# A change to a kernel

A Trainium2 kernel in raw Bass. Each change is traced through the code before it is run; then its result is given, and at the end why.

## The inputs

From the reference program:

~~~python
D_MODEL = 1024
BATCH = 1
SEQ = 256
DEPTH = 2
CTX_LEN = 256
GRID_W = 64
Q_BLOCK = 128
ROPE_BASE = 10000.0
NEG_INF = -1e30
EPS = 1e-6
N_ADA = 6
MLA_HEADS = 4
MLA_NOPE = 64
MLA_ROPE = 32
MLA_V = 64
MLA_Q_RANK = 256
MLA_KV_RANK = 128
MLA_SCALE = (MLA_NOPE + MLA_ROPE) ** -0.5
DIFF_HEADS = 4
DIFF_QK = 32
DIFF_V = 2 * DIFF_QK
DIFF_SCALE = DIFF_QK ** -0.5
WIN_HEADS = 4
WIN_KV_HEADS = 2
WIN_GROUP = WIN_HEADS // WIN_KV_HEADS
WIN_DIM = 64
WINDOW = 128
WIN_SCALE = WIN_DIM ** -0.5
NA_HEADS = 4
NA_DIM = 64
NA_ROWS = 8
NA_COLS = 16
NA_SCALE = NA_DIM ** -0.5
FFN_HIDDEN = 4 * D_MODEL
N_BRANCH = 4
BRANCH_WIDTHS = (MLA_HEADS * MLA_V, DIFF_HEADS * DIFF_V, WIN_HEADS * WIN_DIM, NA_HEADS * NA_DIM)
MIX_WIDTH = sum(BRANCH_WIDTHS)
IN_WIDTH = sum(IN_SPLITS)
kernel_name = 'hybrid_gated_mixer_dit_block'
_drawn_inputs = setup_inputs
def setup_inputs(seed: int = 0) -> dict:
    key = jax.random.key(seed)
    ks = jax.random.split(key, 24)
    D = D_MODEL
    def nrm(k, shape, scale):
        return scale * jax.random.normal(k, shape, jnp.float32)
    return {
        'x': nrm(ks[0], (BATCH, SEQ, D), 1.0),
        'c': nrm(ks[1], (BATCH, D), 1.0),
        'ctx': nrm(ks[2], (BATCH, CTX_LEN, D), 1.0),
        'c_ctx': nrm(ks[3], (D,), 1.0),
        'w_ada': nrm(ks[4], (DEPTH, D, N_ADA * D), 0.5 * D ** -0.5),
        'b_ada': nrm(ks[5], (DEPTH, N_ADA * D), 0.02),
        'norm_mix': 1.0 + nrm(ks[6], (DEPTH, D), 0.02),
        'norm_ffn': 1.0 + nrm(ks[7], (DEPTH, D), 0.02),
        'w_in': nrm(ks[8], (DEPTH, D, IN_WIDTH), D ** -0.5),
        'mla_q_norm': 1.0 + nrm(ks[9], (DEPTH, MLA_Q_RANK), 0.02),
        'mla_kv_norm': 1.0 + nrm(ks[10], (DEPTH, MLA_KV_RANK), 0.02),
        'w_uq': nrm(ks[11], (DEPTH, MLA_Q_RANK, MLA_HEADS * (MLA_NOPE + MLA_ROPE)), MLA_Q_RANK ** -0.5),
        'w_ukv': nrm(ks[12], (DEPTH, MLA_KV_RANK, MLA_HEADS * (MLA_NOPE + MLA_V)), MLA_KV_RANK ** -0.5),
        'diff_lambda': nrm(ks[13], (DEPTH, 4, DIFF_QK), 0.1),
        'diff_subln': 1.0 + nrm(ks[14], (DEPTH, DIFF_V), 0.02),
        'win_sink': nrm(ks[15], (DEPTH, WIN_HEADS), 0.5),
        'na_rpb': nrm(ks[16], (DEPTH, NA_HEADS, 2 * NA_ROWS - 1, 2 * NA_COLS - 1), 0.1),
        'w_gate': nrm(ks[17], (DEPTH, D, N_BRANCH * D), D ** -0.5),
        'b_gate': nrm(ks[18], (DEPTH, N_BRANCH * D), 0.02),
        'w_branch': nrm(ks[19], (DEPTH, MIX_WIDTH, D), (MIX_WIDTH // N_BRANCH) ** -0.5),
        'w_out': nrm(ks[20], (DEPTH, D, D), D ** -0.5),
        'w_ff1': nrm(ks[21], (DEPTH, D, FFN_HIDDEN), D ** -0.5),
        'w_ff2': nrm(ks[22], (DEPTH, FFN_HIDDEN, D), FFN_HIDDEN ** -0.5),
        'final_norm': 1.0 + nrm(ks[23], (D,), 0.02),
    }
def setup_inputs(seed=0):
    import zlib
    import numpy as np
    out = dict(_drawn_inputs(seed))
    spreads = {}
    factors = {'norm_mix': 8.0,
     'norm_ffn': 4.439,
     'mla_q_norm': 8.0,
     'mla_kv_norm': 8.0,
     'diff_lambda': 8.0,
     'diff_subln': 8.0,
     'win_sink': 8.0,
     'na_rpb': 8.0,
     'b_gate': 8.0,
     'final_norm': 2.868}
    for name, (base, spread) in spreads.items():
        noise = np.random.default_rng([zlib.crc32(name.encode()), seed]).standard_normal(out[name].shape)
        drawn = base * np.exp(spread * noise) if base else spread * noise
        out[name] = jnp.asarray(drawn.astype(out[name].dtype))
    for name, factor in factors.items():
        out[name] = (out[name] * factor).astype(out[name].dtype)
    return out
~~~

## The kernel

This version passes the check below. Parts that the changes do not touch are left out, as marked.

~~~python
from contextlib import ExitStack
import numpy as np
import concourse.bass as bass
from concourse import mybir
F32 = mybir.dt.float32
F32R = mybir.dt.float32r
ALU = mybir.AluOpType
ACT = mybir.ActivationFunctionType
AX_X = mybir.AxisListType.X
P = 128
D = 1024
KD = D // P
CTX = 256
LAT = 256
TOK = CTX + LAT
DEPTH = 2
FFN = 4 * D
EPS = 1e-6
MASKED = -1e30
HEADS = 4
NA_SCALE = WIN_SCALE = 64 ** -0.5
DIFF_SCALE = 32 ** -0.5
MLA_SCALE = 96 ** -0.5
GRID_W = 64
RPB_PAD = 127
RPB_ROW = GRID_W * RPB_PAD
LAMBDA_INIT = [0.8 - 0.6 * float(np.exp(-0.3 * layer)) for layer in range(DEPTH)]
C_CQ, C_CKV, C_DQ, C_DK, C_DV = 0, 256, 416, 672, 928
C_WQ, C_WKV, C_NQ, C_NK, C_NV = 1184, 1440, 1696, 1952, 2208
V_MLA, V_DIFF, V_NA, V_WIN, V_WIDTH = 0, 256, 512, 768, 896
_PAR = [("norm_mix", KD), ("norm_ffn", KD), ("b_ada", 48), ("q_norm", 2), ("kv_norm", 1),
        ("subln", 1), ("b_gate", 32), ("lam", 128), ("sink", HEADS)]
PAR_LAYER = sum(w for _, w in _PAR)
PAR_WIDTH = DEPTH * PAR_LAYER + KD
def par_at(layer, name):
    off = layer * PAR_LAYER
    for n, w in _PAR:
        if n == name:
            return off, off + w
        off += w
    raise KeyError(name)
_CON = [("ident", P), ("ones", P), ("head_ones", 2), ("rot64", P), ("rot32", P),
        ("cos64", LAT), ("sin64", LAT), ("cos32", LAT), ("sin32", LAT),
        ("band", 2 * LAT), ("near", 2 * LAT)]
CON_WIDTH = sum(w for _, w in _CON)
def con_at(name):
    off = 0
    for n, w in _CON:
        if n == name:
            return off, off + w
        off += w
    raise KeyError(name)
def constants():
    c = {"ident": np.eye(P), "ones": np.ones((P, P)), "head_ones": np.kron(np.eye(2), np.ones((64, 1)))}
    for dim in (64, 32):
# ... lines 56 to 67 left out
        c[f"cos{dim}"] = np.tile(np.cos(ang), (P // dim, 1))
        c[f"sin{dim}"] = np.tile(np.sin(ang), (P // dim, 1))
# ... lines 70 to 79 left out
SLOTS = 4
RING = 5
ATTN_RING = 3
QUARTERS = 4
HID = FFN // QUARTERS // P
PAIRS = HEADS // 2
ADA_BATCHES = [(0, 0, 8), (0, 8, 16), (1, 0, 24)]
ADA_ROWS = 4 * max(n for _, _, n in ADA_BATCHES)
def items_of(layer):
    parts = ("lat", "ctx") if layer < DEPTH - 1 else ("lat",)
    def pairs(kind, which, part):
        return [(kind, p, part, t) for p in which for t in range(2)]
# ... lines 92 to 103 left out
FF_ORDER = [("f1", 0), ("f1", 1), ("f2", 0), ("f1", 2), ("f2", 1), ("f1", 3), ("f2", 2), ("f2", 3)]
def ada_blocks(batch):
    layer, first, n = ADA_BATCHES[batch]
    return [(batch, layer, first + i, i) for i in range(n)]
def units_of(layer):
    out = [("a", *b) for b in ada_blocks(0)] if layer == 0 else []
    out += ["cq", "ckv", "nq", "nk", "nv", "wq", "wkv", "dq", "dk", "dv", "uq", "ukv"]
    if layer == 0:
        out += [("a", *b) for n in (1, 2) for b in ada_blocks(n)]
    for m in range(KD):
        out += [("g", m, 0), ("g", m, 1), ("b", m)]
    out += [("o", i) for i in range(4)]
    for kind, q in FF_ORDER:
        out += [(kind, q, i) for i in range(4)]
    return out
# ... lines 119 to 145 left out
    for kind, q in FF_ORDER:
        out += [((kind, q, m), a if kind == "f1" else v) for m in range(KD)]
    return out
UNITS = [(layer, u) for layer in range(DEPTH) for u in units_of(layer)]
UNIT_AT = {key: i for i, key in enumerate(UNITS)}
GROUPS = [((layer, n), e) for layer in range(DEPTH) for n, e in groups_of(layer)] + [
    ((DEPTH, "n1"), "dve"), ((DEPTH, "n1b"), "dve")]
GROUP_AT = {key: i for i, (key, _) in enumerate(GROUPS)}
ROPES = ["rwq0", "rwq1", "rwk", "rkr", "rdq0", "rdq1", "rdk0", "rdk1", "ruq0", "ruq1", "ruq2", "ruq3"]
def emptied(g):
    engine = GROUPS[g][1]
    return engine, sum(e == engine for _, e in GROUPS[:g + 1])
EMPTIED = [emptied(g) for g in range(len(GROUPS))]
def bank_of(g):
    inside = [isinstance(n, tuple) and n[0] in ("T", "PV") for (_, n), _ in GROUPS[:g + 1]]
    banks = [i % ATTN_RING if x else i % RING for i, x in enumerate(inside)]
    before = [i for i in range(g) if banks[i] == banks[g]]
    return banks[g], before[-1] if before else None
BANK_OF = [bank_of(g) for g in range(len(GROUPS))]
def slices_of(kind):
    if kind == "uq":
        return [(0, 384)], (2, 384)
    if kind == "ukv":
        return [(0, 512)], (1, 512)
    if kind == "ckv":
        return [(0, 128), (64, 96)], (KD, 160)
    if kind[0] == "b":
        return [(0, 128)], (KD, 128)
    return [(0, 128), (128, 128)], (KD, 256)
SLICES = [(u, i) for u, (_, kind) in enumerate(UNITS) for i in range(len(slices_of(kind)[0]))]
SLICE_AT = {key: n for n, key in enumerate(SLICES)}
LOW_BY = ["pool" if UNITS[u][1][0] == "a" and u >= UNIT_AT[0, "ukv"] + 3 and i == 1 else "dve" for u, i in SLICES]
def low_count(n):
    return sum(e == LOW_BY[n] for e in LOW_BY[:n + 1])
def last_group(n):
    u, i = SLICES[n]
    layer, kind = UNITS[u]
    if isinstance(kind, str):
        both = {"cq": ("cq0", "cq1"), "ckv": ("ckv", "kr"), "nq": ("nq0", "nq1"), "nk": ("nk0", "nk1"),
                "nv": ("nv3", "nv3"), "wq": ("wq0", "wq1"), "wkv": ("wkv3", "wkv3"), "dq": ("dq0", "dq1"),
                "dk": ("dk0", "dk1"), "dv": ("dv3", "dv3"), "uq": ("uq3",), "ukv": ("uv3",)}
        return GROUP_AT[layer, both[kind][i]]
    if kind[0] == "a":
# ... lines 189 to 196 left out
FIRST_SQUARES = {5: (0, 1, 2), 6: (3, 4, 5), 7: (6, 7)}
ADA_UNITS = [u for u, (_, kind) in enumerate(UNITS) if kind[0] == "a"]
def tokens_of(layer):
    first = 0 if layer < DEPTH - 1 else CTX
    return first, TOK - first
def block_program(nc, xT, c2, con_in, par_in, rpb, w_ada, w_in, w_uq, w_ukv, w_gate, w_branch, w_out,
                  w_ff1, w_ff2, out):
    base = -(-nc.sbuf_base // 64) * 64
    at = [base]
    def place(size):
        here = at[0]
        at[0] += -(-size // 64) * 64
        return here
    def sb(name, shape, dtype=F32, offset=None):
        size = 4 * int(np.prod(shape[1:]))
        return nc.alloc_sbuf_tensor_at(name, shape, dtype, offset=place(size) if offset is None else offset)
# ... lines 213 to 216 left out
    par = sb("par", [P, PAR_WIDTH])
    raw = sb("raw", [P, SLOTS, 1024])
    w_hi = sb("w_hi", [P, SLOTS, 1024], F32R)
    w_lo = sb("w_lo", [P, SLOTS, 1024], F32R)
    scratch = sb("scratch", [P, 4, TOK])
    square_sum = sb("square_sum", [P, TOK])
# ... lines 223 to 258 left out
    y_lo = sb("y_lo", [P, KD, TOK], F32R, offset=qp_at + 16384)
    hid_hi = [sb("hid_hi0", [P, HID, TOK], F32R, offset=kv_at), sb("hid_hi1", [P, HID, TOK], F32R, offset=qp_at)]
    hid_lo = [sb("hid_lo0", [P, HID, TOK], F32R, offset=kv_at + 16384),
              sb("hid_lo1", [P, HID, TOK], F32R, offset=qp_at + 16384)]
    out_sb = sb("out_sb", [P, KD, LAT], offset=qp_at)
    latent = mq
    def cc(name, lo=0, hi=None):
        a, b = con_at(name)
        return con[:, a + lo:(b if hi is None else a + hi)]
    def pp(layer, name, i=None):
        a, b = par_at(layer, name)
        return par[:, a:b] if i is None else par[:, a + i:a + i + 1]
    NEG_LAM, SUBLN, LAM_SUM, LAM_EXP, NEG_SINK = 0, 1, 2, 4, 8
    def head_out(kind, h):
        return {"na": nq, "win": wq, "diff": dq, "mla": mq}[kind][:, h // 2, :]
    BRANCH_TILES = [head_out("mla", 0), head_out("mla", 2), head_out("diff", 0), head_out("diff", 2),
                    head_out("win", 0), head_out("win", 2), head_out("na", 0), head_out("na", 2)]
    with ExitStack() as ctx:
        ps = ctx.enter_context(nc.psum_tensor("ps", [P, RING + 2, 512], F32))
        ada_ps = ctx.enter_context(nc.psum_tensor("ada_ps", [P, 512], F32))
        scores = [ps[:, RING:RING + 2, :], ps[:, ATTN_RING:ATTN_RING + 2, :]]
        def sem(name):
            return ctx.enter_context(nc.semaphore(name))
        raw_landed = [sem(f"raw_landed{i}") for i in range(SLOTS)]
        bias_landed = sem("bias_landed")
        x_landed = sem("x_landed")
        c_landed = sem("c_landed")
        small_landed = sem("small_landed")
        stored = sem("stored")
        w_hi_done = sem("w_hi_done")
        w_lo_by_dve = sem("w_lo_by_dve")
        w_lo_by_pool = sem("w_lo_by_pool")
        group_done = sem("group_done")
        by_act = sem("by_act")
# ... lines 293 to 333 left out
        def wait_group(eng, layer, name):
            eng.wait_ge(group_done, GROUP_AT[layer, name] + 1)
        def wait_emptied(eng, layer, name):
            engine, n = EMPTIED[GROUP_AT[layer, name]]
            eng.wait_ge(by_act if engine == "act" else by_dve, n)
        def bank(layer, name):
            return ps[:, BANK_OF[GROUP_AT[layer, name]][0], :]
        def slice_view(tensor, n):
            u, i = SLICES[n]
            slices, (k, _) = slices_of(UNITS[u][1])
            w = slices[i][1]
            return tensor[:, n % SLOTS, :k * w].rearrange("p (k c) -> p k c", k=k)
        def wait_low(eng, n):
            eng.wait_ge(w_lo_by_pool if LOW_BY[n] == "pool" else w_lo_by_dve, low_count(n))
        def wait_slot(eng, n):
            if n < SLOTS:
                return
            g = last_group(n - SLOTS)
            if g is None:
                eng.wait_ge(ada_done, ADA_UNITS.index(SLICES[n - SLOTS][0]) + 1)
            else:
                eng.wait_ge(group_done, g + 1)
        def cuts_after(u):
            mine = [SLICE_AT[u, i] + SLOTS for i in range(len(slices_of(UNITS[u][1])[0]))]
            return [n for n in mine if n < len(SLICES)]
        n_items = [len(items_of(layer)) for layer in range(DEPTH)]
        item_base = [sum(n_items[:layer]) for layer in range(DEPTH + 1)]
        norms = [(layer, n) for layer in range(DEPTH) for n in ("n1", "n2")] + [(DEPTH, "n1")]
        def norm_at(layer, n):
            return norms.index((layer, n))
        def norm_tokens(layer, n):
            if layer == DEPTH:
                return CTX, LAT
            return (0, TOK) if n == "n1" else tokens_of(layer)
        RSTD_AT = {(layer, n): 4 * layer + i + 1 for layer in range(DEPTH) for i, n in enumerate(("n1", "cs", "ds", "n2"))}
        RSTD_AT[DEPTH, "n1"] = 4 * DEPTH + 1
        DIAG_AT = {(layer, n): 5 * layer + i + 1 for layer in range(DEPTH) for i, n in enumerate(("n1", "cs", "ds0", "ds1", "n2"))}
        DIAG_AT[DEPTH, "n1"] = 5 * DEPTH + 1
        def parts_of(n):
            return [(0, 0, CTX), (1, CTX, TOK)] if n == TOK else [(1, 0, n)]
        def query_count(layer, j):
            return sum(it[0] != "mla" for prev in range(layer) for it in items_of(prev)) + sum(
                it[0] != "mla" for it in items_of(layer)[:j + 1])
        block = ctx.enter_context(nc.Block())
        def load_bias(eng, layer, pair):
            for t in range(2):
                for half in range(2):
                    r = 2 * t + half
                    for i in range(2):
                        start = rpb[layer, 2 * pair + i, 7 - r:8 - r, 63:64]
                        src = bass.AP(tensor=start.tensor, offset=start.offset,
                                      ap=[[RPB_PAD - 1, 64], [RPB_ROW, 4], [1, 64]])
                        dst = bias[64 * half:64 * half + 64, i, t, :].rearrange("p (w c) -> p w c", w=4)
                        eng.dma_start(dst, src).then_inc(bias_landed, 16)
        @block.sync
        def _(sp):
            def load(n):
                u, i = SLICES[n]
                layer, kind = UNITS[u]
                if n >= SLOTS:
                    sp.wait_ge(w_hi_done, n - SLOTS + 1)
                    wait_low(sp, n - SLOTS)
                first, width = slices_of(kind)[0][i]
                if kind == "uq":
                    src, c0 = w_uq[layer], 0
                elif kind == "ukv":
                    src, c0 = w_ukv[layer], 0
                elif isinstance(kind, str):
                    src = w_in[layer]
                    c0 = {"cq": C_CQ, "ckv": C_CKV, "nq": C_NQ, "nk": C_NK, "nv": C_NV, "wq": C_WQ,
                          "wkv": C_WKV, "dq": C_DQ, "dk": C_DK, "dv": C_DV}[kind]
                elif kind[0] == "a":
                    src, c0 = w_ada[kind[2]], kind[3] * 256
                elif kind[0] == "g":
                    src, c0 = w_gate[layer], (2 * kind[2] + i) * D + kind[1] * P - first
                elif kind[0] == "b":
                    src, c0 = w_branch[layer], kind[1] * P
                elif kind[0] == "o":
                    src, c0 = w_out[layer], kind[1] * 256
                elif kind[0] == "f1":
                    src, c0 = w_ff1[layer], kind[1] * HID * P + kind[2] * 256
                else:
                    r0 = kind[1] * HID * P
                    src, c0 = w_ff2[layer][r0:r0 + HID * P], kind[2] * 256
                src = src[:, c0 + first:c0 + first + width].rearrange("(k p) c -> p k c", p=P)
                sp.dma_start(slice_view(raw, n), src).then_inc(raw_landed[n % SLOTS], 16)
            sp.dma_start(cvec[:], c2).then_inc(c_landed, 16)
            for n in range(SLOTS):
                load(n)
            sp.dma_start(par[:], par_in).then_inc(small_landed, 16)
            sp.dma_start(con[:], con_in).then_inc(small_landed, 16)
            for n in range(SLOTS, len(SLICES)):
                if n == 2 * SLOTS:
                    sp.dma_start(x[:], xT).then_inc(x_landed, 16)
                if n == 4 * SLOTS:
                    load_bias(sp, 0, 0)
                load(n)
            for m in range(KD):
                sp.wait_ge(out_ready, m + 1)
                sp.dma_start(out[m * P:(m + 1) * P, :], out_sb[:, m, :]).then_inc(stored, 16)
            sp.wait_ge(stored, 16 * KD)
        @block.tensor
        def _(pe):
            def begin(layer, name):
                here, before = BANK_OF[GROUP_AT[layer, name]]
                if before is not None:
                    engine, n = EMPTIED[before]
                    pe.wait_ge(by_act if engine == "act" else by_dve, n)
                return ps[:, here, :]
            def have_slice(n):
                pe.wait_ge(w_hi_done, n + 1)
                wait_low(pe, n)
                return slice_view(w_hi, n), slice_view(w_lo, n)
            def have_both(u):
                n = SLICE_AT[u, 0]
                assert n % 2 == 0
                have_slice(n)
                have_slice(n + 1)
                return [w[:, n % SLOTS:n % SLOTS + 2, :].rearrange("p s (k c) -> p k s c", k=KD) for w in (w_hi, w_lo)]
            def product3(dst, lhs, rhs, first, last):
                (lh, ll), (rh, rl) = lhs, rhs
                pe.matmul(dst, lh, rh, start=first, stop=False)
                pe.matmul(dst, lh, rl, start=False, stop=False)
                return pe.matmul(dst, ll, rh, start=False, stop=last)
            def weights_by_tokens(layer, name, n, c0, width, acts, first, ready=None):
                dst = begin(layer, name)[:width, 0:TOK - first]
                hi, lo = have_slice(n)
                kt = hi.shape[1]
                for k in range(kt):
                    if ready is not None:
                        pe.wait_ge(ready[0], ready[1] + k + 1)
                    mm = product3(dst, (hi[:, k, c0:c0 + width], lo[:, k, c0:c0 + width]),
                                  (acts[0][:, k, first:TOK], acts[1][:, k, first:TOK]), k == 0, k == kt - 1)
                mm.then_inc(group_done, 1)
            def two_while_arriving(layer, names, u, acts, first, hi_ready, lo_ready, before):
                dst = [begin(layer, name)[:, 0:TOK - first] for name in names]
                parts = [have_slice(SLICE_AT[u, i]) for i in range(2)]
                for k in range(KD):
                    pe.wait_ge(hi_ready, before + k + 1)
                    for i in range(2):
                        for w in parts[i]:
                            pe.matmul(dst[i], w[:, k], acts[0][:, k, first:TOK], start=(k == 0 and w is parts[i][0]), stop=False)
                    pe.wait_ge(lo_ready, before + k + 1)
                    for i in range(2):
                        mm = pe.matmul(dst[i], parts[i][0][:, k], acts[1][:, k, first:TOK], start=False, stop=(k == KD - 1))
                        if k == KD - 1:
                            mm.then_inc(group_done, 1)
            def tokens_by_weights(layer, name, t, cols, kt, acts, k0=0):
                dst = begin(layer, name)
                for k in range(kt):
                    rh, rl = cols(0, k), cols(1, k)
                    width = int(np.prod(rh.shape[1:]))
                    tt = slice(t * P, (t + 1) * P)
                    mm = product3(dst[:, 0:width], (acts[0][:, k0 + k, tt], acts[1][:, k0 + k, tt]), (rh, rl),
                                  k == 0, k == kt - 1)
                mm.then_inc(group_done, 1)
            def sums_of_squares(layer, name):
                t0, n = norm_tokens(layer, name)
                dst = begin(layer, name)
                pe.wait_ge(square_added, (KD - 2) * (norm_at(layer, name) + 1))
                for t in range(n // P):
                    pe.matmul(dst[:, t:t + 1], square_sum[:, t * P:(t + 1) * P], cc("ones", 0, 1),
                              start=(t == 0), stop=False, skip_group_check=True)
                pe.wait_ge(squares_ready, KD * (norm_at(layer, name) + 1))
                for t in range(n // P):
                    mm = pe.matmul(dst[:, t:t + 1], scratch[:, (KD - 1) % 4, t * P:(t + 1) * P], cc("ones", 0, 1),
                                   start=False, stop=(t == n // P - 1), skip_group_check=True)
                mm.then_inc(group_done, 1)
            def spread(layer, name, key, blocks, b0=0):
                pe.wait_ge(diag_ready, DIAG_AT[layer, key])
                dst = begin(layer, name)
                pe.matmul(dst[:, 0:blocks * P], cc("ones"), diag[:, b0:b0 + blocks, :].rearrange("p a b -> p (a b)"),
                          start=True, stop=True).then_inc(group_done, 1)
            def ada_block(u):
                _, batch, _, _, i = UNITS[u][1]
                size = ADA_BATCHES[batch][2]
                hi, lo = have_both(u)
                at_ = ADA_ROWS - 4 - 4 * i
                if batch and i == 0:
                    pe.wait_ge(ada_rows_ready, batch)
                for k in range(KD):
                    for w in (hi, lo):
                        mm = pe.matmul(ada_ps[0:4 * size, 0:256], silu_parts[:, k, at_:at_ + 4 * size], w[:, k],
                                       start=(i == 0 and k == 0 and w is hi),
                                       stop=(i == size - 1 and k == KD - 1 and w is lo), skip_group_check=True)
                mm.then_inc(ada_done, 1)
            def ada_turn(batch):
                rows = 4 * ADA_BATCHES[batch][2]
                pe.wait_ge(ada_rows_ready, batch + 1)
                dst = begin(0, ("at", batch))
                for half in range(2):
                    mm = pe.transpose(dst[:, half * P:half * P + rows], ada_rows[0:rows, batch % 2, half * P:(half + 1) * P],
                                      cc("ident", 0, rows)[0:rows])
                mm.then_inc(group_done, 1)
            def rotate(layer, name, src, rows, dim):
                dst = begin(layer, name)
                pe.matmul(dst[rows, 0:LAT], cc(f"rot{dim}")[rows, rows], src[rows, CTX:TOK],
                          start=True, stop=True).then_inc(group_done, 1)
            pe.wait_ge(silu_ready, 1)
            for u in ADA_UNITS[:ADA_BATCHES[0][2]]:
                ada_block(u)
            pe.wait_ge(small_landed, 32)
            for layer in range(DEPTH):
                t0, nt = tokens_of(layer)
                block_at = {name: UNIT_AT[layer, name] for name in units_of(layer)}
                part = {name: [SLICE_AT[u, i] for i in range(len(slices_of(UNITS[u][1])[0]))] for name, u in block_at.items()}
                h = (h_hi, h_lo)
                full = slice(0, P)
# ... lines 542 to 601 left out
                for hd in range(HEADS):
                    weights_by_tokens(layer, f"uk{hd}", part["ukv"][0], hd * P, 64, ckvn, 0)
                one = have_slice(part["ukv"][0])
                for t in range(4):
                    tokens_by_weights(layer, f"uv{t}", t, lambda low, k: one[low][:, k].rearrange(
# ... lines 607 to 613 left out
                def score_item(j):
# ... lines 615 to 630 left out
                    for lane in range(2):
                        if kind == "diff":
                            qa, ka = diff_q[:, 2 * (which % 2) + lane, :], dk[:, which // 2, 0:nkeys]
                        elif kind == "mla":
                            hd = 2 * which + lane
                            qa, ka = mq[0:96, hd, col:col + P], mk[0:96, hd, 0:nkeys]
# ... lines 637 to 641 left out
                def turn_item(j):
                    kind, which, part_, t = items[j]
                    ntile = (TOK if part_ == "lat" else CTX) // P
                    pe.wait_ge(probs_ready, item_base[layer] + j + 1)
                    for lane in range(1 if kind == "diff" else 2):
                        dst = begin(layer, ("T", j, lane))
                        for kt in range(ntile):
                            mm = pe.transpose(dst[:, kt * P:(kt + 1) * P], probs[j % 3][:, lane, kt * P:(kt + 1) * P],
                                              cc("ident"))
                        mm.then_inc(group_done, 1)
# ... lines 652 to 680 left out
                def diff_sums():
                    dst = begin(layer, "ds")
                    for pair in range(2):
                        pe.wait_ge(o_squares, 2 * layer + pair + 1)
                        for t in range(nq_tiles):
                            col = 2 * (pair * nq_tiles + t)
                            mm = pe.matmul(dst[:, col:col + 2], scratch[:, pair, t * P:(t + 1) * P], cc("head_ones"),
                                           start=True, stop=True, skip_group_check=True)
                    mm.then_inc(group_done, 1)
                def diff_spread(pair):
                    pe.wait_ge(diag_ready, DIAG_AT[layer, f"ds{pair}"])
                    dst = begin(layer, f"db{pair}")
                    for a in range(2):
                        mm = pe.matmul(dst[64 * a:64 * a + 64, 0:nt], cc("ones", 0, 64),
                                       diag[:, a * nq_tiles:(a + 1) * nq_tiles, :].rearrange("p a b -> p (a b)"),
                                       start=True, stop=True)
                    mm.then_inc(group_done, 1)
# ... lines 698 to 735 left out
        def _(act):
            def cut(n):
                u = SLICES[n][0]
                act.wait_ge(raw_landed[n % SLOTS], 16 * (n // SLOTS + 1))
                wait_slot(act, n)
                act.activation(slice_view(w_hi, n), slice_view(raw, n), ACT.Copy).then_inc(w_hi_done, 1)
            def cut_after(u, i=None):
                for n in cuts_after(u) if i is None else cuts_after(u)[i:i + 1]:
                    cut(n)
            def next_bias(layer, pair):
                lp, pp_ = (layer, 0) if pair else (layer - 1, 1)
                act.wait_ge(shift_ready, item_base[lp] + items_of(lp).index(("na", pp_, "lat", 1)) + 1)
                load_bias(act, layer, pair)
            def copy_out(layer, name, dst, rows=slice(0, P), width=TOK):
                wait_group(act, layer, name)
                act.activation(dst, bank(layer, name)[rows, 0:width], ACT.Copy).then_inc(by_act, 1)
            def square(layer, name, k):
                t0, n = norm_tokens(layer, name)
                if (layer, name) == (0, "n1"):
                    act.wait_ge(x_landed, 16)
                elif name == "n1":
                    wait_emptied(act, layer - 1, ("f2", QUARTERS - 1, k))
                else:
                    wait_emptied(act, layer, ("o", k))
                if k > 4:
                    act.wait_ge(square_added, (KD - 2) * norm_at(layer, name) + k - 4)
                dst = square_sum[:, 0:n] if k == 0 else scratch[:, k % 4, 0:n]
                act.activation(dst, x[:, k, t0:t0 + n], ACT.Square).then_inc(squares_ready, 1)
            def normed_hi(layer, name):
                t0, n = norm_tokens(layer, name)
                which = 0 if name == "n1" else 1
                for k in range(KD):
                    if k == KD - 1:
                        wait_emptied(act, layer, name + "b")
                    else:
                        act.wait_ge(h_ready, (KD - 1) * norm_at(layer, name) + k + 1)
                    for group, a, b in parts_of(n):
                        ins = act.activation(h_hi[:, k, t0 + a:t0 + b], scratch[:, k % 4, a:b], ACT.Identity,
                                             bias=mods[:, layer, 24 * which + k, group:group + 1])
                    ins.then_inc(h_hi_ready, 1)
# ... lines 776 to 786 left out
            for layer in range(DEPTH):
                t0, nt = tokens_of(layer)
                U = {name: UNIT_AT[layer, name] for name in units_of(layer)}
# ... lines 790 to 842 left out
                def turned(j):
                    kind, hd, part, t = items[j]
                    ntile = (TOK if part == "lat" else CTX) // P
                    if j == 1:
                        act.wait_ge(rope_done, len(ROPES) * (layer + 1))
                    for lane in range(1 if kind == "diff" else 2):
                        wait_group(act, layer, ("T", j, lane))
                        act.activation(probs_t[j % 2][:, 0:ntile, lane * P:(lane + 1) * P],
                                       bank(layer, ("T", j, lane))[:, 0:ntile * P].rearrange("p (k q) -> p k q", q=P),
                                       ACT.Copy).then_inc(by_act, 1)
# ... lines 853 to 878 left out
                for k in (6, 7, 4, 5, 0, 1):
                    act.activation(o_hi[:, k, t0:], BRANCH_TILES[k][:, t0:], ACT.Copy).then_inc(o_hi_ready, 1)
                wait_group(act, layer, "ds")
                for m in range(KD):
                    if m:
# ... lines 884 to 904 left out
                def hidden_hi(q, m):
                    f = (layer * QUARTERS + q) * HID + m
                    act.wait_ge(relu2_ready, f + 1)
                    act.activation(hid_hi[q % 2][:, m, t0:], scratch[:, f % 4, 0:nt], ACT.Copy).then_inc(hid_hi_ready, 1)
                for kind, q in FF_ORDER:
                    for i in range(4):
                        if kind == "f1":
                            for m in (2 * i, 2 * i + 1):
                                f = (layer * QUARTERS + q) * HID + m
                                if f >= 4:
                                    act.wait_ge(hid_lo_ready, f - 3)
                                wait_group(act, layer, ("f1", q, m))
                                act.activation(scratch[:, f % 4, 0:nt], bank(layer, ("f1", q, m))[:, 0:nt],
                                               ACT.Relu).then_inc(by_act, 1)
# ... lines 919 to 932 left out
        def _(dve):
            steps = [0]
            def step(ins):
                steps[0] += 1
                ins.then_inc(vector_step, 1)
                dve.wait_ge(vector_step, steps[0])
            def cut(n):
                if LOW_BY[n] == "dve":
                    dve.wait_ge(w_hi_done, n + 1)
                    dve.tensor_tensor(slice_view(w_lo, n), slice_view(raw, n), slice_view(w_hi, n).bitcast(F32),
                                      ALU.subtract).then_inc(w_lo_by_dve, 1)
            def cut_after(u, i=None):
                for n in cuts_after(u) if i is None else cuts_after(u)[i:i + 1]:
                    cut(n)
            def variance(layer, name, cols, inverse):
                wait_group(dve, layer, name)
                b = bank(layer, name)
                for n, (c0, c1) in enumerate(cols):
                    ins = dve.tensor_scalar(var[:, c0:c1], b[:, c0:c1], inverse[n], EPS, ALU.mult, ALU.add)
                ins.then_inc(by_dve, 1)
            def diagonal(key, layer, blocks, source, b0=0, inc=True):
                ident = cc("ident").unsqueeze(1).to_broadcast([P, blocks, P])
                ins = dve.tensor_tensor(diag[:, b0:b0 + blocks, :], ident, source.unsqueeze(2).to_broadcast([P, blocks, P]),
                                        ALU.mult)
                if inc:
                    ins.then_inc(diag_ready, 1)
            def add_square(layer, name, k):
                n = norm_tokens(layer, name)[1]
                if 0 < k < KD - 1:
                    r = norm_at(layer, name)
                    dve.wait_ge(squares_ready, KD * r + k + 1)
                    if k > 1:
                        dve.wait_ge(square_added, (KD - 2) * r + k - 1)
                    dve.tensor_tensor(square_sum[:, 0:n], square_sum[:, 0:n], scratch[:, k % 4, 0:n],
                                      ALU.add).then_inc(square_added, 1)
            def rstd_of_tokens(layer, name, u):
                t0, n = norm_tokens(layer, name)
                variance(layer, name, [(0, n // P)], [1.0 / D])
                if u is not None:
                    cut_after(u, 1)
                if (layer, name) == (0, "n1"):
                    modulations(0)
                    step(gains(0, 0))
                dve.wait_ge(rstd_ready, RSTD_AT[layer, name])
                diagonal(name, layer, n // P, rstd[:, 0:n // P])
# ... lines 978 to 996 left out
            def modulations(batch):
                layer, first, size = ADA_BATCHES[batch]
                dst = mods[:, layer, 2 * first:2 * (first + size), :].rearrange("p (i h) g -> p h i g", h=2)
                b = pp(layer, "b_ada")[:, 2 * first:2 * (first + size)].rearrange("p (i h) -> p h i", h=2)
                b = b.unsqueeze(3).to_broadcast([P, 2, size, 2])
                wait_group(dve, 0, ("at", batch))
                src = bank(0, ("at", batch))[:, 0:2 * P].rearrange("p (h c) -> p h c", h=2)[:, :, 0:4 * size]
                src = src.rearrange("p h (i v g) -> p v h i g", v=2, g=2)
                step(dve.tensor_tensor(dst, src[:, 0], b, ALU.add))
                dve.tensor_tensor(dst, dst, src[:, 1], ALU.add).then_inc(by_dve, 1)
                wait_emptied(dve, 0, ("at", batch))
            def copy_ada_rows(batch):
                size = ADA_BATCHES[batch][2]
                dve.wait_ge(ada_done, sum(n for _, _, n in ADA_BATCHES[:batch + 1]))
                dve.tensor_copy(ada_rows[0:4 * size, batch % 2, :], ada_ps[0:4 * size, 0:256]).then_inc(ada_rows_ready, 1)
            def gains(layer, which):
                g = pp(layer, "norm_ffn" if which else "norm_mix").unsqueeze(2).to_broadcast([P, KD, 2])
                return dve.scalar_tensor_tensor(gain[:, layer, which], mods[:, layer, 24 * which + KD:24 * which + 2 * KD, :],
                                                1.0, g, ALU.add, ALU.mult)
            def residual(layer, name, mod, k):
                t0, nt = tokens_of(layer)
                wait_group(dve, layer, name)
                for group, a, b in parts_of(nt):
                    xs = x[:, k, t0 + a:t0 + b]
                    ins = dve.scalar_tensor_tensor(xs, bank(layer, name)[:, a:b], mods[:, layer, mod * KD + k, group:group + 1],
                                                   xs, ALU.mult, ALU.add)
                ins.then_inc(by_dve, 1)
# ... lines 1024 to 1046 left out
            for layer in range(DEPTH):
                t0, nt = tokens_of(layer)
                U = {name: UNIT_AT[layer, name] for name in units_of(layer)}
# ... lines 1050 to 1073 left out
                for i in range(3):
# ... lines 1075 to 1077 left out
                    dve.scalar_tensor_tensor(cn_lo[:, i, first:], latent[:, i, 0:TOK - first], gamma,
                                             cn_hi[:, i, first:].bitcast(F32), ALU.mult, ALU.subtract).then_inc(latent_lo, 1)
                cut_after(U["nk"])
                def values(name, v0, width):
                    for t in range(4):
                        wait_group(dve, layer, f"{name}{t}")
                        dve.tensor_copy(v_sb[:, t, v0:v0 + width], bank(layer, f"{name}{t}")[:, 0:width]).then_inc(by_dve, 1)
                def turn_products(names):
                    for name in names:
                        r = len(ROPES) * layer + ROPES.index(name)
                        dim = 64 if name.startswith("rw") else 32
                        rows = slice(64, 96) if name[1] in "ku" else slice(0, P)
                        if r >= 4:
                            dve.wait_ge(rope_done, r - 3)
                        wait_group(dve, layer, name)
                        dve.tensor_tensor(scratch[rows, r % 4, 0:LAT], bank(layer, name)[rows, 0:LAT],
                                          cc(f"sin{dim}")[rows], ALU.mult).then_inc(by_dve, 1)
                values("nv", V_NA, 256)
                cut_after(U["nv"])
# ... lines 1097 to 1153 left out
                def outputs(j):
                    kind, which, part_, t = items[j]
                    c0 = (CTX if part_ == "lat" else 0) + t * P
                    wait_group(dve, layer, ("PV", j))
                    if kind == "diff":
                        rows = slice(64 * (which % 2), 64 * (which % 2) + 64)
                        dst = dq[rows, which // 2, c0:c0 + P]
                    else:
                        rows = slice(0, P)
                        dst = {"na": nq, "win": wq, "mla": mq}[kind][:, which, c0:c0 + P]
                    dve.tensor_copy(dst, bank(layer, ("PV", j))[rows, 0:P]).then_inc(by_dve, 1)
                for j in range(len(items) + 3):
                    if j < len(items):
# ... lines 1167 to 1177 left out
                variance(layer, "ds", [(0, 4 * nq_tiles)], [1.0 / 64])
                dve.wait_ge(rstd_ready, RSTD_AT[layer, "ds"])
                for pair in range(2):
                    r = rstd[:, 2 * pair * nq_tiles:2 * (pair + 1) * nq_tiles].rearrange("p (t a) -> p t a", a=2)
# ... lines 1182 to 1216 left out
                def hidden_lo(q, m):
                    f = (layer * QUARTERS + q) * HID + m
                    dve.wait_ge(hid_hi_ready, f + 1)
                    dve.tensor_tensor(hid_lo[q % 2][:, m, t0:], scratch[:, f % 4, 0:nt],
                                      hid_hi[q % 2][:, m, t0:].bitcast(F32), ALU.subtract).then_inc(hid_lo_ready, 1)
# ... lines 1222 to 1238 left out
        def _(pool):
            steps = [0]
            def step(ins):
                steps[0] += 1
                ins.then_inc(gpsimd_step, 1)
                pool.wait_ge(gpsimd_step, steps[0])
            def power(layer, name, cols):
                wait_emptied(pool, layer, name)
                if RSTD_AT[layer, name] > 1:
                    key = {v: k for k, v in RSTD_AT.items()}[RSTD_AT[layer, name] - 1]
                    last = "ds1" if key[1] == "ds" else key[1]
                    pool.wait_ge(diag_ready, DIAG_AT[key[0], last])
                pool.tensor_tensor(rstd[:, 0:cols], var[:, 0:cols], neg_half[:, 0:cols], ALU.pow).then_inc(rstd_ready, 1)
            pool.memset(silu_parts[:].bitcast(F32), 0.0).then_inc(silu_zero, 1)
# ... lines 1253 to 1256 left out
            for layer in range(DEPTH):
# ... lines 1258 to 1260 left out
                def ready_bias(pair):
                    pool.wait_ge(bias_landed, 128 * (layer * PAIRS + pair + 1))
                    b = bias[:].rearrange("p i t k -> p i (t k)")
                    near = cc("near").unsqueeze(1).to_broadcast([P, 2, 2 * LAT])
                    pool.tensor_tensor(b, b, near, ALU.add).then_inc(bias_ready, 1)
                    pool.wait_ge(bias_ready, layer * PAIRS + pair + 1)
# ... lines 1267 to 1285 left out
                def cut_low(u):
                    for n in cuts_after(u):
                        if LOW_BY[n] == "pool":
                            pool.wait_ge(w_hi_done, n + 1)
                            pool.tensor_tensor(slice_view(w_lo, n), slice_view(raw, n), slice_view(w_hi, n).bitcast(F32),
                                               ALU.subtract).then_inc(w_lo_by_pool, 1)
                            pool.wait_ge(w_lo_by_pool, low_count(n))
                power(layer, "n1", TOK // P)
                ready_bias(0)
                power(layer, "cs", nq_tiles + 4)
                def finish_rope(name, tile):
                    r = len(ROPES) * layer + ROPES.index(name)
                    dim = 64 if name.startswith("rw") else 32
                    rows = slice(64, 96) if name[1] in "ku" else slice(0, P)
                    wait_emptied(pool, layer, name)
                    part = tile[rows, CTX:TOK]
                    step(pool.tensor_tensor(part, part, cc(f"cos{dim}")[rows], ALU.mult))
                    pool.tensor_tensor(part, part, scratch[rows, r % 4, 0:LAT], ALU.add).then_inc(rope_done, 1)
                    pool.wait_ge(rope_done, r + 1)
                tiles = [wq[:, 0], wq[:, 1], wk[:, 0], mk[:, 0], dq[:, 0], dq[:, 1], dk[:, 0], dk[:, 1]]
# ... lines 1306 to 1324 left out
                power(layer, "ds", 4 * nq_tiles)
# ... lines 1326 to 1336 left out
                for q in range(QUARTERS):
                    for m in range(HID):
                        f = (layer * QUARTERS + q) * HID + m
                        wait_emptied(pool, layer, ("f1", q, m))
                        s = scratch[:, f % 4, 0:nt]
                        pool.tensor_tensor(s, s, s, ALU.mult).then_inc(relu2_ready, 1)
            power(DEPTH, "n1", LAT // P)
def kernel(**inputs):
# ... lines 1345 to 1347 left out
    def columns(v):
        return v.reshape(-1, P).T
    def rows(v):
        return np.broadcast_to(v.reshape(1, -1), (P, v.size))
    par = []
    for layer in range(DEPTH):
# ... lines 1354 to 1358 left out
    feeds = {
# ... lines 1360 to 1363 left out
        "rpb": np.tile(np.pad(a["na_rpb"], ((0, 0), (0, 0), (0, 0), (48, 48))), (1, 1, 1, GRID_W)),
# ... lines 1365 to 1368 left out
    for name, v in feeds.items():
        v = np.ascontiguousarray(v)
        arrays[f"{name}_dram"] = v
        args.append(nc.dram_tensor(f"{name}_dram", v.shape, mybir.dt.from_np(v.dtype), kind="ExternalInput").ap())
    args.append(nc.dram_tensor("out_dram", (D, LAT), F32, kind="ExternalOutput").ap())
# ... lines 1374 to 1377 left out
~~~

## The check

Each version is built for the chip and then run in the instruction-level simulator with its race detector on. The run must end, and the outputs must be finite and agree with the reference within bounds. A version can fail by a data race, a semaphore race, a deadlock, NaN or inf, wrong values, a read of memory that it has not written, or a refusal by the build. The simulator fills memory that was never written with NaN and refuses most reads of bytes that still belong to an earlier tile.

## Change 1, to the kernel above

~~~diff
--- before.py
+++ after.py
@@ -387,47 +387,73 @@
                         eng.dma_start(dst, src).then_inc(bias_landed, 16)
         @block.sync
         def _(sp):
-            def load(n):
+            def source(n):
                 u, i = SLICES[n]
                 layer, kind = UNITS[u]
-                if n >= SLOTS:
-                    sp.wait_ge(w_hi_done, n - SLOTS + 1)
-                    wait_low(sp, n - SLOTS)
                 first, width = slices_of(kind)[0][i]
                 if kind == "uq":
-                    src, c0 = w_uq[layer], 0
-                elif kind == "ukv":
-                    src, c0 = w_ukv[layer], 0
-                elif isinstance(kind, str):
-                    src = w_in[layer]
+                    return w_uq[layer], 0, 2 * P, first, width
+                if kind == "ukv":
+                    return w_ukv[layer], 0, P, first, width
+                if isinstance(kind, str):
                     c0 = {"cq": C_CQ, "ckv": C_CKV, "nq": C_NQ, "nk": C_NK, "nv": C_NV, "wq": C_WQ,
                           "wkv": C_WKV, "dq": C_DQ, "dk": C_DK, "dv": C_DV}[kind]
-                elif kind[0] == "a":
-                    src, c0 = w_ada[kind[2]], kind[3] * 256
-                elif kind[0] == "g":
-                    src, c0 = w_gate[layer], (2 * kind[2] + i) * D + kind[1] * P - first
-                elif kind[0] == "b":
-                    src, c0 = w_branch[layer], kind[1] * P
-                elif kind[0] == "o":
-                    src, c0 = w_out[layer], kind[1] * 256
-                elif kind[0] == "f1":
-                    src, c0 = w_ff1[layer], kind[1] * HID * P + kind[2] * 256
-                else:
-                    r0 = kind[1] * HID * P
-                    src, c0 = w_ff2[layer][r0:r0 + HID * P], kind[2] * 256
-                src = src[:, c0 + first:c0 + first + width].rearrange("(k p) c -> p k c", p=P)
-                sp.dma_start(slice_view(raw, n), src).then_inc(raw_landed[n % SLOTS], 16)
+                    return w_in[layer], 0, D, c0 + first, width
+                if kind[0] == "a":
+                    return w_ada[kind[2]], 0, D, kind[3] * 256 + first, width
+                if kind[0] == "g":
+                    return w_gate[layer], 0, D, (2 * kind[2] + i) * D + kind[1] * P, width
+                if kind[0] == "b":
+                    return w_branch[layer], 0, D, kind[1] * P, width
+                if kind[0] == "o":
+                    return w_out[layer], 0, D, kind[1] * 256 + first, width
+                if kind[0] == "f1":
+                    return w_ff1[layer], 0, D, kind[1] * HID * P + kind[2] * 256 + first, width
+                return w_ff2[layer], kind[1] * HID * P, HID * P, kind[2] * 256 + first, width
+            def load(n):
+                w, r0, rows, c0, width = source(n)
+                if n >= SLOTS:
+                    wait_low(sp, n - SLOTS)
+                sp.dma_start(slice_view(raw, n), w[r0:r0 + rows, c0:c0 + width].rearrange("(k p) c -> p k c", p=P)
+                             ).then_inc(raw_landed[n % SLOTS], 16)
+            def load_turns(run, per_turn, turns):
+                assert per_turn % SLOTS == 0
+                with sp.Fori(0, turns) as turn:
+                    for n in range(run, run + per_turn):
+                        w, r0, rows, c0, width = source(n)
+                        _, r1, _, c1, _ = source(n + per_turn)
+                        if r1 != r0:
+                            src = w[bass.ds(turn * (r1 - r0) + r0, rows), c0:c0 + width]
+                        else:
+                            src = w[r0:r0 + rows, bass.ds(turn * (c1 - c0) + c0, width)]
+                        old = n - SLOTS
+                        step = low_count(old + per_turn) - low_count(old)
+                        sp.wait_ge(w_lo_by_pool if LOW_BY[old] == "pool" else w_lo_by_dve, turn * step + low_count(old))
+                        sp.dma_start(slice_view(raw, n), src.rearrange("(k p) c -> p k c", p=P)
+                                     ).then_inc(raw_landed[n % SLOTS], 16)
+            def load_all(first, last):
+                for n in range(first, last):
+                    load(n)
             sp.dma_start(cvec[:], c2).then_inc(c_landed, 16)
-            for n in range(SLOTS):
-                load(n)
+            load_all(0, SLOTS)
             sp.dma_start(par[:], par_in).then_inc(small_landed, 16)
             sp.dma_start(con[:], con_in).then_inc(small_landed, 16)
-            for n in range(SLOTS, len(SLICES)):
-                if n == 2 * SLOTS:
-                    sp.dma_start(x[:], xT).then_inc(x_landed, 16)
-                if n == 4 * SLOTS:
-                    load_bias(sp, 0, 0)
-                load(n)
+            load_all(SLOTS, 2 * SLOTS)
+            sp.dma_start(x[:], xT).then_inc(x_landed, 16)
+            load_all(2 * SLOTS, 4 * SLOTS)
+            load_bias(sp, 0, 0)
+            n = 4 * SLOTS
+            for layer in range(DEPTH):
+                runs = []
+                if layer == 0:
+                    runs.append((SLICE_AT[UNIT_AT[0, ("a", *ada_blocks(2)[0])], 0], SLOTS, ADA_BATCHES[2][2] * 2 // SLOTS))
+                runs.append((SLICE_AT[UNIT_AT[layer, ("g", 0, 0)], 0], 5 * SLOTS, KD // SLOTS))
+                runs.append((SLICE_AT[UNIT_AT[layer, ("f1", 1, 0)], 0], 2 * KD, QUARTERS - 1))
+                for run, per_turn, turns in runs:
+                    load_all(n, run)
+                    load_turns(run, per_turn, turns)
+                    n = run + per_turn * turns
+            load_all(n, len(SLICES))
             for m in range(KD):
                 sp.wait_ge(out_ready, m + 1)
                 sp.dma_start(out[m * P:(m + 1) * P, :], out_sb[:, m, :]).then_inc(stored, 16)
~~~

### Trace

1. The diff, hunk by hunk.
 - `load(n)` is split. `source(n)` returns tensor, first row, row count, first column and width.
 - `load` drops `sp.wait_ge(w_hi_done, n - SLOTS + 1)` and keeps `wait_low`. It touches `raw` and `raw_landed`.
 - `load_turns` is new: a runtime loop on the SP queue, with wait values `turn * step + low_count(old)` and DRAM offsets affine in `turn`.
 - `load_all` is the static loop. The positions of the `x` and bias loads are written out.
 - Per layer there are up to three runs: ada batch 2, gate and branch, FFN. The rest stays static.

2. Slice numbers are needed first.
 - Layer 0: ada batch 0 is 8 units, slices 0..15. Ten `w_in` units are slices 16..35, `uq` is 36 and `ukv` is 37 (unit 19).
 - Batch 1 has 16 units, slices 38..69. Batch 2 has 24 units, slices 70..117.
 - Gate and branch take 5 slices for each m: 118..157. `o` is 158..165 and the FFN is 166..229.
 - Layer 1 starts at 230 with no ada units: 22 slices to 251, gates from 252.

3. Is the dropped `w_hi_done` wait needed before `raw` is overwritten? ACT reads `raw` in `cut` and its completion increments `w_hi_done`. The low cut, on DVE or Pool, begins with `wait_ge(w_hi_done, n + 1)`, and its own increment comes at completion. SP waits for that increment through `wait_low(sp, n - SLOTS)`. Both readers are therefore ordered before the DMA, the ACT read through the low cut. The removal closes on that chain.

4. Do the static sources still name the same bytes?
 - For `g`, the old column was c0 + first with `- first` inside c0, so (2*kind[2]+i)*D + kind[1]*P. The new one is equal.
 - `ckv` slice 1 is C_CKV + 64, width 96, as before. `uq` takes 256 rows and `ukv` 128, matching the ranks.
 - `b` has first 0. `f2` keeps r0 = kind[1]*1024 with 1024 rows (HID is 8).
 - The `x` load stays before slice 8 and the bias load before slice 16. All match.

5. Who makes each low part? `LOW_BY` is "pool" only for `a` units with u >= 22 and i == 1. Unit 22 holds slices 42 and 43, so the Pool slices are 43, 45, ..., 117. That is (117-43)/2+1 = 38 slices. All others are DVE. Layer 1 adds none, and the only printed increment of `w_lo_by_pool` is in `cut_low`, under that condition.

6. First run: run 70, per_turn 4, turns 12, covering 70..117.
 - The old slices in turn 0 are 66..69: even ones DVE, odd ones Pool. In turn 11 they are 110..113, with the same parity.
 - For old 67, the Pool count is (67-43)/2+1 = 13. For 71 it is 15, so step is 2. Turn 5 waits for 23, and slice 87 is the 23rd Pool slice.
 - For old 66, the Pool slices up to 66 are 12, so the DVE count is 55. For 70 it is 71-14 = 57, step 2. Correct.
 - Columns: slice 70 is block 0 at 0 and slice 74 is block 2 at 512. The last access, turn 11 of slice 73, ends at 11*512+384+128 = 6144, the tensor width.
 - The slot n % 4 is constant because per_turn is 4. This run closes.

7. Second run in layer 0: run 118, per_turn 20, turns 2.
 - Columns move by 4*128 = 512 each turn for `g` and `b`, and slots repeat because 20 % 4 = 0. The addresses are right.
 - Are the waits linear? The body is emitted once, with `LOW_BY[old]` taken at the turn 0 index. In turn 0, old runs 114..133: 114 DVE, 115 Pool, 116 DVE, 117 Pool, the rest DVE. In turn 1 it runs 134..153, all DVE.
 - n = 118: old 114 has DVE count 115-36 = 79, and 134 has 135-38 = 97, so step is 18. Turn 1 waits for 97. Correct.
 - n = 119: old 115 is Pool, `low_count(115)` = 37. `low_count(135)` counts the DVE entries, because `LOW_BY[135]` is "dve": 136-38 = 98. Step is 98-37 = 61, a difference of two different counters.

8. The emitted wait for n = 119 is `w_lo_by_pool >= turn * 61 + 37`.
 - Turn 0: 37, met once slice 115 is cut. Correct.
 - Turn 1 (slice 139): 98. By step 5 the semaphore can reach only 38. The wait should have named `w_lo_by_dve` at 98. Can any later work raise the Pool count? No Pool low slice lies beyond 117 in either layer, so no order of execution meets it.
 - The same holds for n = 121, old 117: `low_count(137)` = 100, `low_count(117)` = 38, so turn 1 asks for 100. SP never reaches it.

9. What follows the stop? SP issues slices up to 138 and blocks before 139. Slot 3 was last filled by slice 135, leaving `raw_landed[3]` at 16*34 = 544. ACT's `cut(139)` waits for 16*(139//4+1) = 560 and stops. `w_hi_done` stays below 140, so the DVE low cut stops too. SP's stores, behind the loop in its own queue, are never issued. Every queue that needs slice 139 blocks.

10. The remaining runs, briefly.
 - FFN, layer 0: `("f1", 1, 0)` is slice 174, per_turn 16, turns 3, covering (f1 1, f2 0), (f1 2, f2 1), (f1 3, f2 2). `f1` columns move 1024; `f2` rows move 1024 through the `r1 != r0` branch. Old starts at 170, all DVE, step 16. Correct.
 - Layer 1 gates, run 252: old starts at 248, all DVE, step 20. Correct.
 - `load_all` then takes 222..229 as the head of the next stretch, in order, with no slice lost.

11. Could something fail earlier? The loop and `bass.ds` with an affine start are forms whose builder checks are not printed; nothing visible makes an operand illegal, since the destination is static SBUF and only the DRAM side moves. Before slice 139 every computed wait equals the static one, so no early refill of `raw` precedes the block.

12. Weighing: the dropped `w_hi_done` wait closes through the low cut, and the addresses close. One fault is certain on every schedule: in turn 1 of the first gate run, SP waits for 98 on a semaphore that stops at 38. The forecast is a hang during layer 0's gate and branch weights, before any output is stored. A build refusal of the loop form is a small residue.

Verdict before the run: it deadlocks (chance of passing: 3 in 100).

### Result

The version deadlocked.

~~~text
DeadlockException: Deadlock detected!
simulate(): machine quiescent with 19 timeline(s) still parked — deadlock:
  core 0 I-12052: parked on SemWait { wait: SyncWait { sync_type: semaphore, id: 103, ant_name: Some("raw_landed3"), wait_mode: sem_ge_imm, wait_value: Some(560), wait_reg: None }, receive_overhead_ns: 4 }
  core 0 I-14493: parked on SemWait { wait: SyncWait { sync_type: semaphore, id: 109, ant_name: Some("w_hi_done"), wait_mode: sem_ge_imm, wait_value: Some(140), wait_reg: None }, receive_overhead_ns: 7 }
  core 0 I-16380: parked on SemWait { wait: SyncWait { sync_type: semaphore, id: 114, ant_name: Some("by_dve"), wait_mode: sem_ge_imm, wait_value: Some(95), wait_reg: None }, receive_overhead_ns: 35 }
[cut]
~~~

## Trying a fix

Steps 7 and 8 found it: SP's `w_lo_by_pool` target for slice 139 is 98 against 38 available. As step 9 predicted, the first parked line waits for `raw_landed3` at 560, the second for `w_hi_done` at 140. SP's own line is not in the printed part.

~~~diff
--- before.py
+++ after.py
@@ -428,6 +428,11 @@
                             src = w[r0:r0 + rows, bass.ds(turn * (c1 - c0) + c0, width)]
                         old = n - SLOTS
-                        step = low_count(old + per_turn) - low_count(old)
-                        sp.wait_ge(w_lo_by_pool if LOW_BY[old] == "pool" else w_lo_by_dve, turn * step + low_count(old))
+                        later = LOW_BY[old + per_turn]
+                        if LOW_BY[old] != later:
+                            assert turns == 2
+                            wait_low(sp, old)
+                        count = sum(e == later for e in LOW_BY[:old + 1])
+                        step = low_count(old + per_turn) - count
+                        sp.wait_ge(w_lo_by_pool if later == "pool" else w_lo_by_dve, turn * step + count)
                         sp.dma_start(slice_view(raw, n), src.rearrange("(k p) c -> p k c", p=P)
                                      ).then_inc(raw_landed[n % SLOTS], 16)
~~~

Slices 119 and 121 keep constant Pool waits of 37 and 38. Their DVE targets are 79 and 80 in turn 0, already awaited for slices 118 and 120, then 98 and 100 in turn 1. Both counters reach these, so no wait asks for more than the static loads did. Waits elsewhere keep their values. The remaining risk is a fault in the later runtime loops, whose addresses and counts the trace found consistent, so a pass is likely. Chance of passing: 88 in 100.

The patched version passed the check.

The run confirms that the mixed waits were the fault and that the check finds no second one behind them; the patched version was not run on a chip. It cures the fault, keeps all loops, and gives up nothing: the extra waits are already met where they are not needed. The new assertion sees a change of engine only between turns 0 and 1. A longer run that changes later would pass unseen; none here does.

## Why change 1 failed

The rule that decides the case comes from the code: a wait emitted once in this runtime loop fixes one semaphore and a target that is affine in `turn`. In every turn that target must be one that the semaphore can reach before the load is issued, and the waits of the body, together with those before the loop, must cover the low cut of that turn's old slice. Where the turns need different engines, a wait for each engine in the body does this. Before the change, `load` called `wait_low(sp, n - SLOTS)` for each slice by itself, which protected slice 139 by naming DVE for old slice 135. A chip would hang too, since the count is unreachable in the code; the Trainium skill's page "Debugging Trainium Hangs" lists unsatisfiable waits as a cause.

The trace in hindsight. Steps 7 to 9 decided it, and they hold: the mixed step, the unreachable count and the stop before slice 139. The failing run had already passed the build, and the patched version ran to the end with all its loops in place, which settles step 11's doubt about the loop and `bass.ds` forms. The second bad wait, for old slice 117 with 100 asked, was never reached in the failing run; the same patched lines mend it. The `w_hi_done` wait stays dropped in the patched version, as step 3 allowed.

To carry over. When static waits are folded into a runtime loop, check for every body position that all turns wait on the same semaphore, or that each engine involved has its own wait. Check also that each target, constant or affine in the turn, can be reached in every turn and is no lower than the count needed in the turns that rely on it, especially where the ring's lookback crosses into slices handled by another engine.
